# A change to a kernel

A Trainium2 kernel in raw Bass. Each change is traced through the code before it is run; then its result is given, and at the end why.

## The inputs

From the reference program:

~~~python
D_MODEL = 1024
BATCH = 1
SEQ = 512
DEPTH = 2
CHUNK = 64
N_META = 16
Q_BLOCK = 128
EPS = 1e-5
N_A_LAYERS = DEPTH // 2
N_B_LAYERS = DEPTH - N_A_LAYERS
DIFF_HEAD_DIM = 64
DIFF_HEADS = D_MODEL // (2 * DIFF_HEAD_DIM)
DIFF_V_DIM = 2 * DIFF_HEAD_DIM
ROPE_THETA = 500000.0
ROT_DIM = DIFF_HEAD_DIM // 4
MLA_HEADS = D_MODEL // 64
MLA_NOPE = 64
MLA_ROPE = 32
MLA_V = 64
Q_LORA = 3 * D_MODEL // 8
KV_LORA = D_MODEL // 4
MLA_ROPE_THETA = 10000.0
D_FF = 128 * ((8 * D_MODEL // 3 + 127) // 128)
CONV_W = 3
DEPTH_2 = 1
CONV_WIDTH = D_MODEL
CONV_K = 3
HEAD_DIM = 64
N_Q_HEADS = 8
N_KV_HEADS = 2
GQA_GROUP = N_Q_HEADS // N_KV_HEADS
WINDOW = 128
BLOCK = WINDOW
ROPE_THETA_2 = 10000.0
Q_WIDTH = N_Q_HEADS * HEAD_DIM
KV_WIDTH = N_KV_HEADS * HEAD_DIM
D_FF_2 = 2816
FFN_CONV_K = 3
IN_SIZES = (CONV_WIDTH, CONV_WIDTH, CONV_WIDTH, Q_WIDTH, KV_WIDTH, KV_WIDTH, D_MODEL, D_MODEL)
IN_WIDTH = sum(IN_SIZES)
IN_SPLITS = tuple(int(c) for c in np.cumsum(IN_SIZES)[:-1])
def setup_inputs(seed=0):
    out = dict(first_inputs(seed))
    for name, value in second_inputs(seed + 1).items():
        if name != "x":
            out[name + "_2"] = value
    return out
def setup_inputs(seed=0):
    import zlib
    import numpy as np
    out = dict(_drawn_inputs(seed))
    spreads = {}
    factors = {'kv_norm': 8.0,
     'kv_a_norm': 8.0,
     'b_attn_norm': 8.0,
     'b_q_a_norm': 8.0,
     'ffn_conv_b': 7.058,
     'norm_mix_w_2': 2.924,
     'b_attn_out_2': 44.136,
     'sinks_2': 43.346,
     'norm_ffn_w_2': 13.546,
     'ffn_conv_b_2': 18.775,
     'norm_final_w_2': 8.3,
     'b_in_2': 3.637}
    for name, (base, spread) in spreads.items():
        noise = np.random.default_rng([zlib.crc32(name.encode()), seed]).standard_normal(out[name].shape)
        drawn = base * np.exp(spread * noise) if base else spread * noise
        out[name] = __import__('jax').numpy.asarray(drawn.astype(out[name].dtype))
    for name, factor in factors.items():
        out[name] = (out[name] * factor).astype(out[name].dtype)
    return out
~~~

## The kernel

This version passes the check below. Parts that the changes do not touch are left out, as marked.

~~~python
from contextlib import ExitStack
import numpy as np
import concourse.bass as bass
from concourse import mybir
F32 = mybir.dt.float32
F32R = mybir.dt.float32r
I32 = mybir.dt.int32
ALU = mybir.AluOpType
ACT = mybir.ActivationFunctionType
AX = mybir.AxisListType
P = 128
D = 1024
KD = D // P
META = 16
SEQ = 512
T1 = META + SEQ
T2 = SEQ
T3 = SEQ + 4
CH = T1 // 2
HEADS_A = 8
HEADS_B = 16
PAIRS = HEADS_B // 2
NOPE, ROPE = 64, 32
QB = 96
KKV = 2
KQ = 3
# ... lines 27 to 35 left out
J_A = 0
J_WO = J_A + 4 * HEADS_A
# ... lines 38 to 50 left out
TL_WO = 0
# ... lines 52 to 69 left out
N_A, N_SUB, N_F0, N_DD, N_KV, N_KQ, N_BO, N_FIN1, N_MIX, N_F2, N_FIN2 = 0, 1, 9, 10, 11, 12, 13, 14, 15, 16, 17
ACC = {N_F0: 1, N_DD: 10, N_KV: 19, N_KQ: 20, N_BO: 22, N_FIN1: 31, N_MIX: 40, N_F2: 49, N_FIN2: 58}
SQ = {N_A: 0, N_SUB: 8, N_F0: 16, N_DD: 24, N_KV: 32, N_KQ: 34, N_BO: 37, N_FIN1: 45, N_MIX: 53, N_F2: 61, N_FIN2: 69}
X_A, X_F0, X_KV, X_CKV, X_CQ, X_F1, X_C, X_AO, X_F2 = 0, 8, 16, 24, 26, 29, 37, 45, 49
G_WO, G_F0, G_DQ, G_BO, G_F1, G_CO, G_MX, G_F2 = 0, 8, 30, 38, 46, 68, 76, 84
# ... lines 75 to 131 left out
def wait(eng, semaphore, value):
    if not isinstance(value, int) or value > 0:
        eng.wait_ge(semaphore, value)
def program(nc, x_t, stream, params, positions, out):
    tabs_dram = nc.inline_tensor(rotary_tables(), "rotary_tables").ap()
    consts_dram = nc.inline_tensor(shape_constants(), "shape_constants").ap()
    with ExitStack() as ctx:
        def sb(name, shape, dt=F32):
            return ctx.enter_context(nc.sbuf_tensor(name, shape, dt))
        def sem(name):
            return ctx.enter_context(nc.semaphore(name))
# ... lines 143 to 148 left out
        g_hi = sb("g_hi", [P, KD, T1], F32R)
        g_lo = sb("g_lo", [P, KD, T1], F32R)
        par = sb("par", [P, NPAR])
        cst = sb("cst", [P, 3 * P + 2])
        ones = sb("ones", [P, P])
        small = sb("small", [P, 128])
        acc = sb("acc", [P, T1])
        r = sb("r", [P, T1])
        sq = sb("sq", [P, 2, T1])
# ... lines 158 to 170 left out
        o_buf = carve(KD * T1).rearrange("p (k t) -> p k t", k=KD)
# ... lines 172 to 174 left out
        cos_r = carve(T1)
        sin_r = carve(T1)
# ... lines 177 to 237 left out
        sums = small[:, 8:16]
# ... lines 239 to 242 left out
        sub_gain = small[:, 32:33]
# ... lines 244 to 257 left out
        ps = ctx.enter_context(nc.psum_tensor("ps", [P, 8, 512], F32))
# ... lines 259 to 270 left out
        chunk_taken = sem("chunk_taken")
# ... lines 272 to 291 left out
        sq_ready = sem("sq_ready")
        acc_step = sem("acc_step")
        ss_ready = sem("ss_ready")
        ln_done = sem("ln_done")
        r_ready = sem("r_ready")
        xh_done = sem("xh_done")
        x_ready = sem("x_ready")
        gh_done = sem("gh_done")
        g_ready = sem("g_ready")
# ... lines 301 to 306 left out
        qk_ready = sem("qk_ready")
# ... lines 308 to 312 left out
        exp_done = sem("exp_done")
# ... lines 314 to 318 left out
        o_taken = sem("o_taken")
        sub_step = sem("sub_step")
# ... lines 321 to 385 left out
        def output_b(h, idx):
            rows = slice(64 * (idx % 2), 64 * (idx % 2) + 64)
            nq = unit(idx)[1]
            bank = (2, 2, 3, 3, 3)[idx] if h + 1 < HEADS_B else (4, 4, 7, 7, 7)[idx]
            return ps[rows, bank, 0:P] if idx < 4 else ps[rows, bank, P:P + nq]
# ... lines 391 to 398 left out
        def piece_end(piece):
            if closes_half(piece):
                return half_done, J_P + half_of(piece) + 1
            n = PIECES.index(piece)
# ... lines 403 to 407 left out
        def _(sp):
# ... lines 409 to 417 left out
            with sp.Fori(0, HALVES // 4 - 1) as i:
# ... lines 419 to 429 left out
        def _(pool):
            def lo_part(j, i=0):
                pool.wait_ge(hi_ready, j + 1 + 4 * i)
                wait(pool, half_done, j - 3 + 4 * i)
                for c in range(0, HW, HW // LO_CUTS):
                    cols = slice(c, c + HW // LO_CUTS)
                    last = nc.gpsimd.tensor_tensor(w_lo[:, j % 4, cols], w_raw[:, j % 4, cols],
                                                   w_hi[:, j % 4, cols].bitcast(F32), ALU.subtract)
# ... lines 438 to 443 left out
            with pool.Fori(0, HALVES // 4 - 1) as i:
# ... lines 445 to 450 left out
            for m, c in ((0, 0), (0, 256), (1, 0)):
                hm = h[:, m, META + c:META + c + 256]
                nc.gpsimd.tensor_tensor(hm, hm, acc[:, c:c + 256], ALU.mult).then_inc(fin_pool, 1)
        @block.tensor
        def _(pe):
            def passes(out_ap, j, b, xh, xl, k, cols, first, last):
                s, c = j % 4, slice(b * P, (b + 1) * P)
                nc.tensor.matmul(out_ap, w_hi[:, s, c], xh[:, k, cols], start=first, stop=False)
                nc.tensor.matmul(out_ap, w_hi[:, s, c], xl[:, k, cols], start=False, stop=False)
                return nc.tensor.matmul(out_ap, w_lo[:, s, c], xh[:, k, cols], start=False, stop=last)
            def tile(j, tl, blocks, xh, xl, T, ready, i=0):
                pe.wait_ge(lo_ready, j + 1 + 4 * i)
                wait(pe, tile_taken, tl - 1 + 4 * i)
                for bank, t0, n in chunks(T):
                    for b in range(blocks):
                        if ready and not bank:
                            pe.wait_ge(ready[0], ready[1] + b + 1)
# ... lines 468 to 480 stand in the diff
            def tile_pair(j, tl, blocks, xh, xl, T, ready, begun=False):
                if not begun:
                    for m in range(2):
                        for n in range(len(chunks(T))):
                            pair_blocks(j, tl, m, n, blocks, xh, xl, T, ready)
                pe.wait_ge(ready[0], ready[1] + blocks)
                for m in range(2):
                    for bank, t0, n in chunks(T):
                        last = passes(ps[:, 2 * ((j + m) % 2) + bank, 0:n], j + m, blocks - 1, xh, xl, blocks - 1,
                                      slice(t0, t0 + n), False, True)
                    last.then_inc(half_done, 1)
            def tiles(j, tl, n, blocks, xh, xl, T, ready, after_first=None, paired=False, begun=False):
                done = 0
                if paired:
                    tile_pair(j, tl, blocks, xh, xl, T, ready, begun)
                    done = 2
                if after_first:
                    tile(j, tl, blocks, xh, xl, T, ready)
                    after_first()
                    done = 1
                turns = (n - done) // 4
                if turns > 1 and tl > 1:
                    with pe.Fori(0, turns) as i:
                        for m in range(4):
                            tile(j + done + m, tl + done + m, blocks, xh, xl, T, ready, i)
# ... lines 506 to 514 stand in the diff
            def ffn(j, tl, x0, g0, T, norm):
                for n, g in enumerate(GROUPS):
                    tiles(j, tl, 2 * g, KD, x_hi, x_lo, T, (x_ready, x0),
                          None if n else lambda: norm_sum(ACC[norm] + 9, T))
                    j, tl = j + 2 * g, tl + 2 * g
                    tiles(j, tl, KD, g, g_hi, g_lo, T, (g_ready, g0), paired=True)
                    j, tl, g0 = j + KD, tl + KD, g0 + g
            def first_sum(k):
                pe.wait_ge(sq_ready, k + 1)
                for bank, t0, n in chunks(T1):
                    last = nc.tensor.matmul(ps[:, 6 + bank, 0:n], ones[:, :], o_buf[:, k, t0:t0 + n],
# ... lines 526 to 534 stand in the diff
                        pe.wait_ge(lo_ready, J_A + 4 * hd + b // 6 + 1)
                    if isinstance(hd, int) and hd == 0 and p == 0:
                        pe.wait_ge(x_ready, X_A + k + 1)
                    last = passes(ps[:, c, 0:CH], J_A + b // 6, b % 6, x_hi, x_lo, k,
                                  slice(c * CH, c * CH + CH), k == 0, k == KD - 1)
                    if isinstance(hd, int) and hd == 0 and p == 0 and k < KD - 3:
                        first_sum(k + 3)
                    if c and (b % 6 == 5):
                        last.then_inc(half_done, 1)
                if p < 5:
                    last.then_inc(chunk_done, 1)
            def scores(hd, turn, idx):
                t, nq, q0 = unit(idx)
                if idx == 0:
                    pe.wait_ge(qk_ready, 2 * hd + 2)
                wait(pe, exp_done, 5 * hd + idx)
# ... lines 551 to 559 left out
            def transposes(hd, turn, idx):
# ... lines 561 to 565 left out
                if idx == 0:
                    pe.wait_ge(v_ready, hd + 1)
                    wait(pe, o_taken, u)
# ... lines 569 to 571 left out
                bank, c = (6, t * P) if t < 4 else (7, 0)
                last = nc.tensor.transpose(ps[:, bank, c:c + P], pb[:, 0:P], ident)
                last.then_inc(t_done, 1)
            def values(hd, turn, idx):
                t, nq, _ = unit(idx)
                u = 5 * hd + idx
                up, par_ = (turn + idx) % 2, turn % 2
                pe.wait_ge(pt_ready, u + 1)
                wait(pe, o_taken, u)
                o = ps[:, 7, P:P + nq]
                for b in range(t):
                    nc.tensor.matmul(o, v_tok[:, par_, b * P:b * P + P], pt[:, up, b * P:b * P + nq],
                                     start=b == 0, stop=False)
                nc.tensor.matmul(o, v_meta[:, par_, 0:P], pt_meta[:, up, 0:nq],
                                 start=t == 0, stop=True).then_inc(pv_done, 1)
            def value_transposes(hd, par_):
                pe.wait_ge(chunk_taken, 6 * hd + 6)
                wait(pe, pt_ready, 5 * hd)
                wait(pe, o_taken, 5 * hd)
# ... lines 591 to 593 left out
            def value_group(n):
                b, c = divmod(n, 2)
                t0, nt = (META + P * b, P) if b < 4 else (0, META)
                cols = slice(512 * c, 512 * c + 512)
                wait(pe, v_group_taken, n - 1)
                for k in range(KKV):
                    s, o = (J_B + k) % 4, ps[0:nt, 4 + n % 2, :]
                    nc.tensor.matmul(o, x_hi[:, k, t0:t0 + nt], w_hi[:, s, cols], start=k == 0, stop=False)
                    nc.tensor.matmul(o, x_lo[:, k, t0:t0 + nt], w_hi[:, s, cols], start=False, stop=False)
                    last = nc.tensor.matmul(o, x_hi[:, k, t0:t0 + nt], w_lo[:, s, cols], start=False, stop=k == KKV - 1)
# ... lines 604 to 607 left out
            def piece_b(piece):
                kind, j = piece[0], J_P + half_of(piece)
                wait(pe, piece_taken, PIECES.index(piece))
                pe.wait_ge(lo_ready, j + 1)
                pe.wait_ge(x_ready, X_CKV + (KKV if kind == "k" else KKV + KQ))
                n, b0, k0 = {"k": (KKV, 0, 0), "q": (KQ, KKV, KKV), "r": (KQ, KKV + KQ, KKV)}[kind]
                for c in range(2):
                    for k in range(n):
                        last = passes(ps[:, c, 0:CH], j, b0 + k, x_hi, x_lo, k0 + k, slice(c * CH, c * CH + CH),
                                      k == 0, k == n - 1)
                last.then_inc(piece_end(piece)[0], 1)
# ... lines 619 to 634 left out
            def transposes_b(h, idx):
                t, pb, dst = 4 - idx, prob_b[idx], transposed_b(idx)
                pe.wait_ge(p_ready_b, 5 * h + idx + 1)
                wait(pe, pt_ready_b, 5 * h + (1 if idx > 1 else 0))
                for b in range(t):
                    nc.tensor.transpose(dst[:, b * P:b * P + P], pb[:, META + b * P:META + b * P + P], ident)
                nc.tensor.transpose(dst[:, t * P:t * P + P], pb[:, 0:P], ident).then_inc(t_done_b, 1)
# ... lines 642 to 656 left out
            def head_b(h):
                more = h + 1 < HEADS_B
                def output_blocks(m, n):
                    pair_blocks(J_BO, TL_BO, m, n, KD, g_hi, g_lo, T3, (g_ready, G_BO))
# ... lines 661 to 663 left out
                if h == HEADS_B - 2:
                    fills = [None, lambda: output_blocks(0, 0)]
                elif not more:
                    fills = [lambda: output_blocks(0, 1), lambda: output_blocks(1, 0)]
                fills += [None] * (2 - len(fills))
                transposes_b(h, 0), transposes_b(h, 1)
                if more:
# ... lines 671 to 675 left out
                if more:
                    for idx in range(2, 5):
                        scores_of_b(h + 1, idx)
                for idx in range(2, 5):
                    transposes_b(h, idx)
                values_of_b(h, 0, 1).then_inc(pv_done_b, 2)
                if fills[1]:
                    fills[1]()
                values_of_b(h, 2, 3)
# ... lines 685 to 712 stand in the diff
            for k in range(3):
                first_sum(k)
            for p in range(6):
                piece_a(0, p)
# ... lines 717 to 732 stand in the diff
                tile(J_DD + m, TL_DD + m, KD, xh, xl, T1, ready)
                if m == 0:
                    norm_sum(ACC[N_DD] + 9, T1)
                if m == 2:
                    norm_sum(ACC[N_KV] + 1, T1)
            pe.wait_ge(lo_ready, J_B + KKV)
# ... lines 739 to 741 left out
            norm_sum(ACC[N_KQ] + 2, T1)
# ... lines 743 to 756 left out
            tiles(J_BO, TL_BO, KD, KD, g_hi, g_lo, T3, (g_ready, G_BO), paired=True, begun=True)
            ffn(J_F1, TL_F1, X_F1, G_F1, T3, N_BO)
            for m in range(TILES_C):
                tile(J_C + m, TL_C + m, KD, x_hi, x_lo, T2, (x_ready, X_C))
                if m == 0:
                    norm_sum(ACC[N_FIN1] + 17, T2)
                    norm_sum(ACC[N_FIN1] + 18, T2, acc2, bank0=7)
# ... lines 764 to 802 left out
            tiles(J_CO, TL_CO, KD, KD, g_hi, g_lo, T2, (g_ready, G_CO), paired=True)
            tiles(J_AO, TL_AO, KD, 4, x_hi, x_lo, T2, (x_ready, X_AO), paired=True)
            tiles(J_MX, TL_MX, KD, KD, g_hi, g_lo, T2, (g_ready, G_MX), paired=True)
            ffn(J_F2, TL_F2, X_F2, G_F2, T2, N_F2)
            pe.wait_ge(acc_step, ACC[N_FIN2] + KD)
            nc.tensor.matmul(ps[:, 6, 0:T2], ones[:, :], acc[:, 0:T2], start=True, stop=False)
            pe.wait_ge(sq_ready, SQ[N_FIN2] + KD)
            nc.tensor.matmul(ps[:, 6, 0:T2], ones[:, :], sq[:, 1, 0:T2], start=False, stop=True).then_inc(ss_ready, 1)
        @block.vector
        def _(dve):
            V = nc.vector
            def square_sum(m, norm, T, i=0):
                dve.wait_ge(sq_ready, SQ[norm] + m + 1 + 4 * i)
                dve.wait_ge(acc_step, ACC[norm] + m + 1 + 4 * i)
                V.tensor_tensor(acc[:, 0:T], acc[:, 0:T], sq[:, m % 2, 0:T], ALU.add).then_inc(acc_step, 1)
            def clear_acc(norm):
                wait(dve, ss_ready, norm)
                V.memset(acc[:, :], 0.0).then_inc(acc_step, 1)
            def scaled_operand(m, gain, x0, T, i=0):
                g = par[:, bass.ds(PAR[gain] + m + 4 * i, 1)] if not isinstance(i, int) else pcol(gain, m)
                operand(m, h[:, m + 4 * i, tok(T)], g, x0, T, i)
            def operand(m, hm, g, x0, T, i=0):
                V.tensor_scalar(x_hi[:, m + 4 * i, 0:T], hm, g, None, ALU.mult).then_inc(xh_done, 1)
                dve.wait_ge(xh_done, x0 + m + 1 + 4 * i)
                V.scalar_tensor_tensor(x_lo[:, m + 4 * i, 0:T], hm, g, x_hi[:, m + 4 * i, 0:T].bitcast(F32),
                                       ALU.mult, ALU.subtract).then_inc(x_ready, 1)
            def parts(src, hi, lo, done, count, ready):
                V.tensor_copy(hi, src).then_inc(done, 1)
                dve.wait_ge(done, count + 1)
                V.tensor_tensor(lo, src, hi.bitcast(F32), ALU.subtract).then_inc(ready, 1)
            def residual(j, tl, T, norm=None, gain=None, x0=0, Tn=None):
                Tn = Tn or T
                if norm is not None:
                    clear_acc(norm)
                if norm == N_FIN2:
                    for m in range(KD):
# ... lines 839 to 841 left out
                        if m < KD - 1:
                            square_sum(m, norm, Tn)
                    return
                with dve.Fori(0, KD // 4) as i:
                    for m in range(4):
# ... lines 847 to 849 left out
                        if norm is not None:
# ... lines 851 to 853 left out
                            square_sum(m, norm, Tn, i)
            def ffn_pair(j, tl, jj, f, layer, g0, T, i=0):
                pair = FF * layer + f
                def tap(k):
                    o = PAR[f"conv{layer}"] + FF * k + f
                    return par[:, o:o + 1] if isinstance(i, int) else par[:, bass.ds(o + 2 * i, 1)]
# ... lines 860 to 873 left out
                dve.wait_ge(g_ready, g0 + 2 * i)
# ... lines 875 to 879 left out
            def last_residual1(j, tl, T):
                steps, squares = ACC[N_FIN1], SQ[N_FIN1]
                clear_acc(N_FIN1)
                V.memset(acc2, 0.0).then_inc(acc_step, 1)
                for m in range(KD):
# ... lines 885 to 889 left out
                    for n, (total, part) in enumerate(((acc[:, 0:T2], sq[:, m % 2, 0:T2]), (acc2, sq2[:, m % 2, :]))):
                        dve.wait_ge(sq_ready, squares + 2 * m + n + 1)
                        dve.wait_ge(acc_step, steps + 2 + 2 * m + n)
                        V.tensor_tensor(total, total, part, ALU.add).then_inc(acc_step, 1)
            def angle_steps():
                def turn_rest(src, dst, quarter):
                    return [
# ... lines 897 to 903 left out
                        lambda: V.tensor_scalar(dst, dst, 3.1415925, -3.1415925, ALU.min, ALU.max)]
# ... lines 905 to 907 left out
            def first_residual1(j, tl, T):
                steps = angle_steps()
                dve.wait_ge(pos_loaded, 16)
                for m in range(KD):
# ... lines 912 to 914 left out
                    for n in range(3 * m, min(3 * m + 3, len(steps))):
                        wait(dve, ang_step, n)
                        steps[n]().then_inc(ang_step, 1)
            def ffn(j, tl, layer, g0, T, norm, norm_next, gain=None, x0=0, Tn=None):
                f = 0
                V.memset(a_pad[:, 0:2], 0.0).then_inc(hid_step, 1)
                dve.wait_ge(r_ready, norm + 1)
                for n, g in enumerate(GROUPS):
                    with dve.Fori(0, g // 2) as i:
# ... lines 924 to 928 left out
                    elif n < len(GROUPS) - 1:
# ... lines 930 to 934 left out
                    elif layer == 1:
# ... lines 936 to 939 left out
            def rotate(rows, cols, dst, steps):
                V.tensor_tensor(swapped[rows, cols], swapped[rows, cols], sin_r[rows, cols], ALU.mult).then_inc(rot_step, 1)
                dve.wait_ge(rot_step, steps + 1)
                V.tensor_tensor(dst, dst, swapped[rows, cols], ALU.add).then_inc(qk_ready, 1)
            def piece_a(hd, par_, p):
                m, c = divmod(p, 2)
                cols = slice(c * CH, c * CH + CH)
                if p < 5:
                    dve.wait_ge(chunk_done, 5 * hd + p + 1)
                else:
                    dve.wait_ge(half_done, J_A + 4 * hd + 4)
                src = ps[:, c, 0:CH]
                if m == 2:
                    V.tensor_tensor(vt_buf[:, cols], src, r[:, cols], ALU.mult).then_inc(chunk_taken, 1)
                    return
                dst = (k_buf, q_buf)[m]
                if not c:
                    wait(dve, qk_ready, 2 * hd + m)
                V.tensor_tensor(dst[:, par_, cols], src, cos_r[:, cols], ALU.mult).then_inc(rot_step, 1)
                V.stream_shuffle(swapped[:, cols], src, SWAP8).then_inc(chunk_taken, 1)
                if c:
                    dve.wait_ge(chunk_taken, 6 * hd + p + 1)
                    dve.wait_ge(rot_step, 6 * hd + 3 * m + 2)
                    rotate(slice(0, P), slice(0, T1), dst[:, par_, :], 6 * hd + 3 * m + 2)
# ... lines 964 to 974 left out
            def combine(hd, turn, idx):
                t, nq, _ = unit(idx)
                u, slot, nk = 5 * hd + idx, prob_slot(turn, idx), META + P * t
                dve.wait_ge(exp_done, u + 1)
                rec = recips[0:nq, slot:slot + 2]
                V.reciprocal(rec, sums[0:nq, slot:slot + 2]).then_inc(comb_step, 1)
# ... lines 981 to 987 left out
            def take_output(hd, turn, idx):
                t, nq, q0 = unit(idx)
                dve.wait_ge(pv_done, 5 * hd + idx + 1)
                V.tensor_copy(o_buf[:, hd, q0:q0 + nq], ps[:, 7, P:P + nq]).then_inc(o_taken, 1)
# ... lines 992 to 1012 left out
            def output_parts(p):
                dve.wait_ge(o_taken_b, 10 * p + 10)
                parts(o_b[:, p % 2, tok(T3)], g_hi[:, p, 0:T3], g_lo[:, p, 0:T3], gh_done, G_BO + p, g_ready)
            def rotate_queries(g):
                src = ps[:, 0:2, 0:CH]
                dve.wait_ge(*piece_end(("r", g)))
                wait(dve, rope_placed, 4 * g)
                V.stream_shuffle(cut(swapped[:, :], T1), src, SWAP16).then_inc(rope_step, 1)
                V.tensor_tensor(cut(rot_b, T1), src, cut(cos_t[:, :], T1), ALU.mult).then_inc(piece_taken, 1)
# ... lines 1022 to 1026 left out
            def head_b(h):
                more = h + 1 < HEADS_B
# ... lines 1029 to 1032 left out
                if more:
                    maximum_b(h + 1, 0), maximum_b(h + 1, 1)
                if h and h % 2 == 0:
                    output_parts(h // 2 - 1)
                if h % 4 == 2 and h + 2 < HEADS_B:
                    rotate_queries((h + 2) // 4)
                if more:
                    scale_b(h + 1, (0, 1))
# ... lines 1041 to 1067 stand in the diff
                nxt(piece_a, 5)
# ... lines 1069 to 1075 stand in the diff
            V.tensor_tensor(gain_c, par[:, PAR["final_norm"]:PAR["final_norm"] + KD],
                            par[:, PAR["norm_mix"]:PAR["norm_mix"] + KD], ALU.mult).then_inc(gain_c_made, 1)
            dve.wait_ge(gain_c_made, 1)
            V.memset(acc[:, :], 0.0).then_inc(acc_step, 1)
            for m in range(KD):
                dve.wait_ge(x_loaded[m // 2], 16)
                scaled_operand(m, "a_attn_norm", X_A, T1)
# ... lines 1083 to 1087 left out
            V.tensor_scalar(sub_gain, pcol("a_sub"), 1.0 - LAM_INIT, None, ALU.mult).then_inc(lam_step, 1)
            dve.wait_ge(lam_exp_done, 1)
            V.scalar_tensor_tensor(neg_lam, lam_exp[:, 1:2], -LAM_INIT, lam_exp[:, 0:1], ALU.add,
                                   ALU.subtract).then_inc(lam_step, 1)
            dve.wait_ge(tab_loaded, 32)
            dve.wait_ge(r_ready, N_A + 1)
            V.tensor_tensor(cos_r, cos_t, r[:, :], ALU.mult).then_inc(tabs_made, 1)
            V.tensor_tensor(sin_r, sin_t, r[:, :], ALU.mult).then_inc(tabs_made, 1)
            dve.wait_ge(tabs_made, 2)
            dve.wait_ge(lam_step, 4)
# ... lines 1098 to 1111 stand in the diff
            def query_operand(m):
                g = pcol("b_attn_norm", m)
                V.tensor_scalar(g_hi[:, m, :], h[:, m, :], g, None, ALU.mult).then_inc(gh_done, 1)
                dve.wait_ge(gh_done, G_DQ + m + 1)
                V.scalar_tensor_tensor(g_lo[:, m, :], h[:, m, :], g, g_hi[:, m, :].bitcast(F32), ALU.mult,
                                       ALU.subtract).then_inc(g_ready, 1)
            rope = slice(NOPE, QB)
# ... lines 1119 to 1122 left out
            def norm_latent(i, gain, rms, sem_value, count):
                dve.wait_ge(r_ready, sem_value)
# ... lines 1125 to 1127 left out
                parts(latent[:, i, :], x_hi[:, i, :], x_lo[:, i, :], xh_done, X_CKV + count, x_ready)
            for m in range(4):
                query_operand(m)
            dve.wait_ge(r_ready, N_DD + 1)
# ... lines 1132 to 1134 left out
            wait(dve, ss_ready, N_KV)
            dve.wait_ge(sq_ready, SQ[N_KV] + 2)
            V.tensor_tensor(acc[:, :], sq[:, 0, :], sq[:, 1, :], ALU.add).then_inc(acc_step, 1)
# ... lines 1138 to 1159 left out
            wait(dve, ss_ready, N_KQ)
            dve.wait_ge(sq_ready, SQ[N_KQ] + 2)
            V.tensor_tensor(acc[:, :], sq[:, 0, :], sq[:, 1, :], ALU.add).then_inc(acc_step, 1)
            dve.wait_ge(sq_ready, SQ[N_KQ] + 3)
            dve.wait_ge(acc_step, ACC[N_KQ] + 1)
            V.tensor_tensor(acc[:, :], acc[:, :], sq[:, 0, :], ALU.add).then_inc(acc_step, 1)
# ... lines 1166 to 1179 left out
            dve.wait_ge(r_ready, N_FIN1 + 1)
            dve.wait_ge(ss_ready, N_MIX + 1)
# ... lines 1182 to 1184 left out
            dve.wait_ge(r_ready, N_MIX + 1)
# ... lines 1186 to 1189 left out
            def rotate2(m):
# ... lines 1191 to 1202 left out
                for g in range(2):
                    src = slice(64 * g, 64 * g + 64)
                    for e in range(2):
                        last = V.tensor_tensor(k2[64 * e:64 * e + 64, g, :], cc_val[src, :], swapped2[src, :], ALU.add)
                last.then_inc(k2q2_ready, 1)
            def mix(jj, cx):
# ... lines 1209 to 1218 left out
                else:
                    dve.wait_ge(y_ready, 9 + 3 * jj)
                    dve.wait_ge(g_ready, G_CO + jj)
                    V.tensor_tensor(mix_val, mix_conv, cb_val, ALU.mult).then_inc(mix_step, 1)
                    dve.wait_ge(mix_step, 4 * jj + 4)
                    parts(mix_val, g_hi[:, jj, 0:T2], g_lo[:, jj, 0:T2], gh_done, G_CO + jj, g_ready)
# ... lines 1225 to 1283 left out
            for g in range(4):
                parts(o2[:, g, :], x_hi[:, g, 0:T2], x_lo[:, g, 0:T2], xh_done, X_AO + g, x_ready)
            dve.wait_ge(y_ready, TILES_C)
            with dve.Fori(0, KD // 4) as i:
# ... lines 1288 to 1292 left out
            for m in range(KD):
# ... lines 1294 to 1297 left out
                dve.wait_ge(g_ready, G_MX + m)
                V.tensor_tensor(mix_val, y_val[:, m % 2, :], gates[:, m, :], ALU.add).then_inc(merge_step, 1)
                dve.wait_ge(merge_step, m + 1)
                parts(mix_val, g_hi[:, m, 0:T2], g_lo[:, m, 0:T2], gh_done, G_MX + m, g_ready)
# ... lines 1302 to 1304 left out
            dve.wait_ge(r_ready, N_FIN2 + 1)
# ... lines 1306 to 1313 left out
        def _(act):
# ... lines 1315 to 1321 left out
            def hi_part(j, i=0, stride=4):
                if isinstance(j, int) and j >= HALVES:
                    return
                act.wait_ge(raw_loaded[j % 4], 16 * (j // 4 + 1) + 4 * stride * i)
                wait(act, half_done, j - 3 + stride * i)
                A.activation(w_hi[:, j % 4, :], w_raw[:, j % 4, :], ACT.Copy).then_inc(hi_ready, 1)
            def square(src, k, sq0, taken, steps, T, i=0):
                act.wait_ge(*taken)
                wait(act, *steps)
                A.activation(sq[:, k % 2, 0:T], src, ACT.Square).then_inc(sq_ready, 1)
            def inverse_rms(norm, features, T, dst, bank0=6, mean=None, last=False):
                if mean is None:
                    act.wait_ge(ss_ready, norm + 1)
                    src = ps[:, bank0, 0:T2] if T == T2 else ps[:, bank0:bank0 + 2, 0:T // 2]
                else:
                    act.wait_ge(factor_step, 2)
                    src = mean
                A.activation(cut(dst[:, 0:T], T), src, ACT.Ln, bias=eps, scale=1.0 / features).then_inc(ln_done, 1)
                act.wait_ge(ln_done, norm + 1)
                A.activation(ps[:, 7, 0:T] if last else dst[:, 0:T], dst[:, 0:T], ACT.Exp,
                             scale=-0.5).then_inc(r_ready, 1)
            def residual(j, tl, T, norm=None):
                if j + KD + 3 <= HALVES:
                    with act.Fori(0, KD // 4) as i:
                        for m in range(4):
                            hi_part(j + m + 3, i)
                            if norm is not None:
                                square(h[:, m + 4 * i, tok(T)], m, SQ[norm], (tile_taken, tl + m + 1 + 4 * i),
                                       (acc_step, ACC[norm] + m + 4 * i), T)
                else:
                    for m in range(KD):
                        hi_part(j + m + 3)
                        square(h[:, m, tok(T)], m, SQ[norm], (tile_taken, tl + m + 1), (acc_step, ACC[norm] + m), T)
# ... lines 1355 to 1357 left out
            def last_residual1(j, tl):
                for m in range(KD):
                    hi_part(j + m + 3)
                    act.wait_ge(tile_taken, tl + m + 1)
                    act.wait_ge(acc_step, ACC[N_FIN1] + max(2 * m, 2))
                    hm = h[:, m, META:T1]
                    A.activation(sq[:, m % 2, 0:T2], hm, ACT.Square).then_inc(sq_ready, 1)
                    A.activation(sq2[:, m % 2, :], hm, ACT.Square, scale=pcol("final_norm", m)).then_inc(sq_ready, 1)
            def ffn(j, tl, layer, T, norm, norm_next, Tn=None):
                f, pair0 = 0, FF * layer
                for n, g in enumerate(GROUPS):
                    if n == 0:
                        inverse_rms(norm, D, T, r)
                        act.wait_ge(hid_step, pair0 + layer + 1)
                    with act.Fori(0, g // 2) as i:
# ... lines 1373 to 1396 left out
            def exps(hd, turn, idx):
# ... lines 1398 to 1401 left out
                for m in range(2):
                    b, c = s_base(idx, m), slot + m
                    last = A.activation(prob_of(c)[0:nq, 0:nk], flat[0:nq, b:b + nk], ACT.Exp,
                                        bias=neg_max[0:nq, c:c + 1], accum_out=sums[0:nq, c:c + 1])
                last.then_inc(exp_done, 1)
            def take_transposed(hd, turn, idx):
# ... lines 1408 to 1410 left out
                wait(act, pv_done, u - 1)
                if t:
                    A.activation(pt[:, up, 0:t * P], ps[:, 6, 0:t * P], ACT.Copy)
                bank, c = (6, t * P) if t < 4 else (7, 0)
                A.activation(pt_meta[0:META, up, 0:nq], ps[0:META, bank, c:c + nq], ACT.Copy).then_inc(pt_ready, 1)
            def take_values(hd, par_):
# ... lines 1417 to 1431 stand in the diff
                    if idx < 4:
                        exps(hd, par_, idx + 1)
                        if more:
# ... lines 1435 to 1446 stand in the diff
                nt = P if b < 4 else META
                act.wait_ge(*((v_group_done, n + 1) if n < 9 else (half_done, J_P)))
                if n == 8:
                    act.wait_ge(zeros_set, 1)
                A.activation(v_block(b)[0:nt, 512 * c:512 * c + 512], ps[0:nt, 4 + n % 2, :],
                             ACT.Copy).then_inc(v_group_taken, 1)
            def take_piece(piece):
                kind, p = piece
                buf = k_b if kind == "k" else q_b
                act.wait_ge(*piece_end(piece))
# ... lines 1457 to 1482 left out
            def head_b(h):
                more = h + 1 < HEADS_B
                take_transposed_b(h, 0), take_transposed_b(h, 1)
                if more:
                    exps_b(h + 1, 0), exps_b(h + 1, 1)
                take_rest_b(h)
                pieces = [p for p in pieces_in(h) if p[0] != "r"]
                if pieces and h % 4 != 2:
                    take_piece(pieces[0])
                if more:
# ... lines 1493 to 1496 left out
                if pieces and h % 4 == 2:
                    take_piece(pieces[0])
                if h % 4 == 2 and h + 2 < HEADS_B:
                    place_rope(h + 3)
                if h % 4 == 3 and more:
# ... lines 1502 to 1504 left out
                elif h % 2 == 0 and h < 14:
# ... lines 1506 to 1508 left out
            for m in range(KD):
                act.wait_ge(x_loaded[m // 2], 16)
                A.activation(o_buf[:, m, :], h[:, m, :], ACT.Square).then_inc(sq_ready, 1)
# ... lines 1512 to 1514 left out
            act.wait_ge(lam_step, 2)
            A.activation(lam_exp, lam_dot, ACT.Exp).then_inc(lam_exp_done, 1)
            inverse_rms(N_A, D, T1, r)
            for j in range(3, 7):
                hi_part(j)
            act.wait_ge(blocks_clear, 1)
# ... lines 1521 to 1539 stand in the diff
            inverse_rms(N_DD, D, T1, r)
            for m, k in ((0, 0), (1, 1), (2, None), (3, 2), (4, 3), (5, 4)):
                if m:
                    hi_part(J_DD + m + 3)
                if k is not None:
                    norm = N_KV if k < KKV else N_KQ
                    kk = k if k < KKV else k - KKV
                    free = ACC[N_KV] if k < KKV else ACC[N_KQ] + (kk == 2)
                    square(latent[:, k, :], kk, 0, (tile_taken, TL_DD + m + 1), (acc_step, free), T1)
                if m == 2:
                    inverse_rms(N_KV, KKV * P, T1, r_lat)
            for n in range(3):
                take_group(n)
            inverse_rms(N_KQ, KQ * P, T1, r)
# ... lines 1554 to 1579 left out
            for m in range(TILES_C):
                hi_part(J_C + m + 3)
                if m == 0:
                    inverse_rms(N_FIN1, D, T2, r)
                    inverse_rms(N_MIX, D, T2, r2, mean=mean2)
# ... lines 1585 to 1603 left out
                if m == 0:
                    dst = cc_val
                elif m == 1:
                    dst = vt2
                elif m < 6:
                    dst = q2[:, m - 2, :]
                elif jj < KD:
                    dst = (cc_val, cx_val, cb_val)[part]
# ... lines 1612 to 1614 left out
                else:
                    dst, func = gates[:, m - 6 - 3 * KD, :], ACT.Sigmoid
                act.wait_ge(tile_taken, TL_C + m + 1)
                A.activation(dst, y_val[:, m % 2, :], func, bias=pcol("b_in", m)).then_inc(y_ready, 1)
# ... lines 1619 to 1628 left out
            inverse_rms(N_FIN2, D, T2, r, last=True)
            A.activation(acc[:, 0:T2], r[:, 0:T2], ACT.Exp, scale=-0.5).then_inc(r_copied, 1)
def pack_half(*blocks):
    out = np.zeros((P, HW), np.float32)
    for n, b in enumerate(blocks):
        out[:b.shape[0], n * P:n * P + b.shape[1]] = b
    return out
def column_tiles(w, cols=None):
    rows = w.shape[0] // P
    return [pack_half(*(w[k * P:(k + 1) * P, c:c + P] for k in range(rows)))
            for c in (range(0, w.shape[1], P) if cols is None else cols)]
# ... lines 1640 to 1659 left out
def weight_stream(i):
    qkv = i["a_w_qkv"][0]
    halves = []
    for hd in range(HEADS_A):
        blocks = [qkv[k * P:(k + 1) * P, D * part + P * hd:D * part + P * hd + P]
                  for part in (1, 0, 2) for k in range(KD)]
        halves += [pack_half(*blocks[6 * n:6 * n + 6]) for n in range(4)]
# ... lines 1667 to 1676 left out
    for p in range(PAIRS):
        parts = [keys[:, 2 * p:2 * p + 2], queries[:, 2 * p:2 * p + 2, 0:NOPE]]
# ... lines 1679 to 1729 left out
~~~

## The check

Each version is built for the chip and then run in the instruction-level simulator with its race detector on. The run must end, and the outputs must be finite and agree with the reference within bounds. A version can fail by a data race, a semaphore race, a deadlock, NaN or inf, wrong values, a read of memory that it has not written, or a refusal by the build. The simulator fills memory that was never written with NaN and refuses most reads of bytes that still belong to an earlier tile.

## Change 1, to the kernel above

~~~diff
--- before.py
+++ after.py
@@ -468,13 +468,13 @@
                         last = passes(ps[:, 2 * (j % 2) + bank, 0:n], j, b, xh, xl, b, slice(t0, t0 + n),
                                       b == 0, b == blocks - 1)
                 last.then_inc(half_done, 1)
-            def pair_blocks(j, tl, m, n, blocks, xh, xl, T, ready):
+            def pair_blocks(j, tl, m, n, blocks, xh, xl, T, ready, b0=0, b1=KD):
                 bank, t0, width = chunks(T)[n]
-                if not n:
+                if not n and not b0:
                     pe.wait_ge(lo_ready, j + m + 1)
                     wait(pe, tile_taken, tl + m - 1)
-                for b in range(blocks - 1):
-                    if not m and not n:
+                for b in range(b0, min(b1, blocks - 1)):
+                    if not m:
                         pe.wait_ge(ready[0], ready[1] + b + 1)
                     passes(ps[:, 2 * ((j + m) % 2) + bank, 0:width], j + m, b, xh, xl, b, slice(t0, t0 + width),
                            b == 0, False)
@@ -506,9 +506,10 @@
                     done += 4 * turns
                 for m in range(done, n):
                     tile(j + m, tl + m, blocks, xh, xl, T, ready)
-            def norm_sum(steps, T, src=acc, semaphore=acc_step, bank0=6):
+            def norm_sum(steps, T, src=acc, semaphore=acc_step, bank0=6, pieces=0):
                 pe.wait_ge(semaphore, steps)
                 for bank, t0, n in chunks(T):
+                    wait(pe, chunk_taken, pieces + bank if not isinstance(pieces, int) or pieces else 0)
                     last = nc.tensor.matmul(ps[:, bank0 + bank, 0:n], ones[:, :], src[:, t0:t0 + n],
                                             start=True, stop=True)
                 last.then_inc(ss_ready, 1)
@@ -526,9 +527,11 @@
                                             start=k == 0, stop=k == KD - 1)
                 if k == KD - 1:
                     last.then_inc(ss_ready, 1)
-            def piece_a(hd, p):
+            def piece_a(hd, p, summed=None):
                 m, c = divmod(p, 2)
                 wait(pe, chunk_taken, 6 * hd + p - 1)
+                if p == 0 and summed is not None:
+                    pe.wait_ge(ln_done, N_SUB + summed + 1)
                 for k in range(KD):
                     b = KD * m + k
                     if not c and (k == 0 or b % 6 == 0):
@@ -685,28 +688,35 @@
                 values_of_b(h, 4).then_inc(pv_done_b, 3)
                 if not more:
                     output_blocks(1, 1)
-            def sub_sum(n, bank0):
-                pe.wait_ge(r_ready, N_SUB + n - (bank0 > 0))
-                norm_sum(SQ[N_SUB] + n + 1, T1, sq[:, n % 2, :], sq_ready, bank0)
-            def head_a(hd, par_, more=True):
+            def sub_sum(n, par_, bank0=0, pieces=0):
+                pe.wait_ge(r_ready, N_SUB + n)
+                norm_sum(SQ[N_SUB] + n + 1, T1, sq[:, par_, :], sq_ready, bank0, pieces)
+            def output_blocks(m, n, b0, b1):
+                pair_blocks(J_WO, TL_WO, m, n, KD, g_hi, g_lo, T1, (g_ready, G_WO), b0, b1)
+            def head_a(hd, par_, more=True, sums=True, before=True):
                 def step(f, idx):
                     f(hd, par_, idx)
-                def piece(p):
-                    if more:
-                        piece_a(hd + 1, p)
-                    elif p != 4:
-                        sub_sum(min(p, 4), 0)
                 for idx in range(5):
                     if idx < 4:
                         step(scores, idx + 1)
                     elif more:
                         scores(hd + 1, 1 - par_, 0)
                     step(transposes, idx)
-                    piece((0, 1, 2, 3, 5)[idx])
+                    if more:
+                        piece_a(hd + 1, (0, 1, 2, 3, 5)[idx], hd - 2 if before else None)
+                    elif idx == 0:
+                        sub_sum(HEADS_A - 2, 1 - par_)
+                    elif idx < 3:
+                        pe.wait_ge(ln_done, N_SUB + HEADS_A - 1)
+                        output_blocks(0, idx - 1, 0, 5)
+                    elif idx == 3:
+                        output_blocks(0, 0, 5, 6), output_blocks(0, 1, 5, 6)
                     step(values, idx)
-                    if idx == 3:
-                        piece(4)
+                    if more and idx == 3:
+                        piece_a(hd + 1, 4)
                 if more:
+                    if sums:
+                        sub_sum(hd - 1, 1 - par_, 0, 6 * hd + 11)
                     value_transposes(hd + 1, 1 - par_)
             pe.wait_ge(consts_set, 1)
             pe.wait_ge(cst_loaded, 16)
@@ -717,16 +727,19 @@
             scores(0, 0, 0)
             pe.wait_ge(blocks_clear, 1)
             value_transposes(0, 0)
-            head_a(0, 0)
-            with pe.Fori(0, (HEADS_A - 2) // 2) as i:
+            head_a(0, 0, sums=False, before=False)
+            head_a(1, 1, before=False)
+            with pe.Fori(0, (HEADS_A - 4) // 2) as i:
                 for n in range(2):
-                    head_a(2 * i + 1 + n, (1 + n) % 2)
+                    head_a(2 * i + 2 + n, n)
+            head_a(HEADS_A - 2, 0)
             pe.wait_ge(chunk_taken, 6 * HEADS_A)
             head_a(HEADS_A - 1, 1, more=False)
             pe.wait_ge(o_taken, 5 * HEADS_A)
-            for n in range(5, HEADS_A):
-                sub_sum(n, 4 + 2 * (n % 2 == 0))
-            tiles(J_WO, TL_WO, KD, KD, g_hi, g_lo, T1, (g_ready, G_WO), paired=True)
+            output_blocks(0, 0, 6, 7), output_blocks(0, 1, 6, 7)
+            sub_sum(HEADS_A - 1, 1, 4)
+            output_blocks(1, 0, 0, 7), output_blocks(1, 1, 0, 7)
+            tiles(J_WO, TL_WO, KD, KD, g_hi, g_lo, T1, (g_ready, G_WO), paired=True, begun=True)
             ffn(J_F0, TL_F0, X_F0, G_F0, T1, N_F0)
             for m in range(6):
                 xh, xl, ready = (x_hi, x_lo, (x_ready, X_KV)) if m < 3 else (g_hi, g_lo, (g_ready, G_DQ))
@@ -1041,27 +1054,30 @@
                     for idx in range(2, 5):
                         maximum_b(h + 1, idx)
                 take_output_b(h, 0), take_output_b(h, 1)
-            def sub_norm(n):
+            def sub_scale(n):
                 dve.wait_ge(r_ready, N_SUB + n + 1)
-                V.scalar_tensor_tensor(o_buf[:, n, :], o_buf[:, n, :], sub_gain, (cos_r, sin_r)[n % 2],
+                V.scalar_tensor_tensor(o_buf[:, n, :], o_buf[:, n, :], sub_gain, acc[:, :],
                                        ALU.mult, ALU.mult).then_inc(sub_step, 1)
+            def sub_hi(n):
                 dve.wait_ge(sub_step, n + 1)
-                parts(o_buf[:, n, :], g_hi[:, n, :], g_lo[:, n, :], gh_done, G_WO + n, g_ready)
-            def head_a(hd, par_, more=True):
+                V.tensor_copy(g_hi[:, n, :], o_buf[:, n, :]).then_inc(gh_done, 1)
+            def sub_lo(n):
+                dve.wait_ge(gh_done, G_WO + n + 1)
+                V.tensor_tensor(g_lo[:, n, :], o_buf[:, n, :], g_hi[:, n, :].bitcast(F32),
+                                ALU.subtract).then_inc(g_ready, 1)
+            def head_a(hd, par_, more=True, norms=True):
                 def nxt(f, *a):
                     if more:
                         f(hd + 1, 1 - par_, *a)
-                def sub_norm_of(n):
-                    if not more:
-                        sub_norm(n)
                 for idx in range(4):
                     maximum(hd, par_, idx + 1)
-                    if idx:
-                        sub_norm_of(idx - 1)
+                    if norms and idx < 3:
+                        (sub_scale, sub_hi, sub_lo)[idx](hd - 2)
                     combine(hd, par_, idx + 1)
                     nxt(piece_a, idx)
                     take_output(hd, par_, idx)
-                sub_norm_of(3)
+                    if not more and idx > 1:
+                        (sub_scale, sub_hi)[idx - 2](hd - 1)
                 nxt(piece_a, 4)
                 if more:
                     maximum(hd + 1, 1 - par_, 0)
@@ -1069,7 +1085,6 @@
                 take_output(hd, par_, 4)
                 if more:
                     combine(hd + 1, 1 - par_, 0)
-                sub_norm_of(4)
             V.memset(ones[:, :], 1.0)
             V.memset(eps, EPS).then_inc(consts_set, 1)
             dve.wait_ge(par_loaded, 16)
@@ -1098,14 +1113,16 @@
             for p in range(6):
                 piece_a(0, 0, p)
             maximum(0, 0, 0), combine(0, 0, 0)
-            head_a(0, 0)
-            with dve.Fori(0, (HEADS_A - 2) // 2) as i:
+            head_a(0, 0, norms=False)
+            head_a(1, 1, norms=False)
+            with dve.Fori(0, (HEADS_A - 4) // 2) as i:
                 for n in range(2):
-                    head_a(2 * i + 1 + n, (1 + n) % 2)
+                    head_a(2 * i + 2 + n, n)
+            head_a(HEADS_A - 2, 0)
             head_a(HEADS_A - 1, 1, more=False)
+            sub_lo(HEADS_A - 2)
             dve.wait_ge(o_taken, 5 * HEADS_A)
-            for n in range(5, HEADS_A):
-                sub_norm(n)
+            sub_scale(HEADS_A - 1), sub_hi(HEADS_A - 1), sub_lo(HEADS_A - 1)
             residual(J_WO, TL_WO, T1, N_F0, "ffn_norm0", X_F0)
             ffn(J_F0, TL_F0, 0, G_F0, T1, N_F0, N_DD, "kv_norm", X_KV)
             dve.wait_ge(half_done, J_DD)
@@ -1417,15 +1434,18 @@
                 act.wait_ge(vt_done, hd + 1)
                 A.activation(v_tok[:, par_, :], ps[:, 6, :], ACT.Copy)
                 A.activation(v_meta[0:META, par_, :], ps[0:META, 7, 0:P], ACT.Copy).then_inc(v_ready, 1)
-            def sub_square(n):
-                square(o_buf[:, n, :], n, 0, (o_taken, 5 * n + 5), (ss_ready, N_SUB + n - 1), T1)
-            def sub_rms(n):
-                wait(act, sub_step, n - 1)
-                inverse_rms(N_SUB + n, P, T1, (cos_r, sin_r)[n % 2], 0 if n < 5 else 4 + 2 * (n % 2 == 0))
+            def sub_square(n, par_):
+                square(o_buf[:, n, :], par_, 0, (o_taken, 5 * n + 5), (ss_ready, N_SUB + n - 1), T1)
+            def sub_rms(n, bank0=0):
+                wait(act, sub_step, n)
+                inverse_rms(N_SUB + n, P, T1, acc, bank0)
             def head_a(hd, par_, j, i=0, more=True):
+                sums = not isinstance(hd, int) or hd
                 def hi_next(n):
                     if more:
                         hi_part(j + 3 + n, i, 8)
+                if not more:
+                    sub_square(hd - 1, 1 - par_)
                 for idx in range(5):
                     if idx == 4 or not more:
                         take_transposed(hd, par_, idx)
@@ -1435,12 +1455,16 @@
                             take_transposed(hd, par_, idx)
                     elif more:
                         exps(hd + 1, 1 - par_, 0)
-                    if not more:
-                        sub_rms(idx)
-                        sub_square(idx + 2)
+                    if sums and idx == 0:
+                        if more:
+                            sub_square(hd - 1, 1 - par_)
+                        else:
+                            sub_rms(hd - 1)
                     if idx != 1:
                         hi_next((0, None, 1, 2, 3)[idx])
                 if more:
+                    if sums:
+                        sub_rms(hd - 1)
                     take_values(hd + 1, 1 - par_)
             def take_group(n):
                 b, c = divmod(n, 2)
@@ -1521,19 +1545,17 @@
             exps(0, 0, 0)
             take_values(0, 0)
             head_a(0, 0, 4)
-            with act.Fori(0, (HEADS_A - 2) // 2) as i:
+            head_a(1, 1, 8)
+            with act.Fori(0, (HEADS_A - 4) // 2) as i:
                 for n in range(2):
-                    head_a(2 * i + 1 + n, (1 + n) % 2, 8 + 4 * n, i)
-            act.wait_ge(qk_ready, 2 * HEADS_A)
-            sub_square(0), sub_square(1)
+                    head_a(2 * i + 2 + n, n, 12 + 4 * n, i)
+            head_a(HEADS_A - 2, 0, 28)
             head_a(HEADS_A - 1, 1, 0, more=False)
             act.wait_ge(tabs_made, 2)
             act.dma_start(cos_t, tabs_dram[2]).then_inc(tab2_loaded, 16)
             act.dma_start(sin_t, tabs_dram[3]).then_inc(tab2_loaded, 16)
-            for n in range(5, HEADS_A):
-                if n + 2 < HEADS_A:
-                    sub_square(n + 2)
-                sub_rms(n)
+            sub_square(HEADS_A - 1, 1)
+            sub_rms(HEADS_A - 1, 4)
             residual(J_WO, TL_WO, T1, N_F0)
             ffn(J_F0, TL_F0, 0, T1, N_F0, N_DD)
             hi_part(J_DD + 3)
~~~

### Trace

1. Hunks in order.
 - `pair_blocks`: gains `b0`, `b1`; the `ready` wait now also covers n = 1.
 - `norm_sum`: a per-bank wait on `chunk_taken`.
 - PE `piece_a`: a `ln_done` wait at p = 0.
 - PE `sub_sum`, `output_blocks`, `head_a`: sums move into each head on banks 0 and 1; head 7 starts the output projection there.
 - PE driver: heads 0, 1, loop over 2..5, then 6, 7; `sub_sum(7)` on banks 4 and 5; `begun=True`.
 - DVE: `sub_norm` splits into `sub_scale`, `sub_hi`, `sub_lo`; the factor moves from `cos_r`/`sin_r` to `acc`; `g_hi`/`g_lo` are written from head 2 on.
 - ACT: `sub_square`/`sub_rms` per head; weight indices 8, 12+4n, 28; the `qk_ready` wait is removed.

2. Trips and parity. `(HEADS_A - 4) // 2` is 2, so the loop covers heads 2, 3, 4, 5 with turn n = 0, 1, 0, 1; head 6 has turn 0 and head 7 turn 1. ACT: head 1 has j = 8, the loop 12 and 16, then 20 and 24 through stride 8, and head 6 has 28. `hi_part` thus covers 31..34 in head 6, and `residual` continues at 35. Same sequence as the old 8+4n over three trips.

3. Is `sq` overwritten before its sum? `sub_square(hd - 1, 1 - par_)` uses slot (hd-1)%2 and waits for `ss_ready` at `N_SUB + n - 1` = n. The sums finished then are N_A and sub 0..n-2, so the last reader of that slot is finished. `o_taken` 5n+5 covers all five units of head n. `sq_ready` reaches 8+n+1, which is what `SQ[N_SUB] + n + 1` asks. Closed.

4. Are banks 0 and 1 free for the sum at the end of head hd? `pieces = 6 * hd + 11`. DVE increments `chunk_taken` once per piece, so piece 4 of head hd+1 gives 6hd+11 (bank 0) and piece 5 gives 6hd+12 (bank 1). For hd = 1 these are 17 and 18. The matmul on bank 0 may run while DVE reads bank 1, a different bank, which the Trainium skill's PSUM page allows. The previous reader, Ln of sub n-1, is covered by `pe.wait_ge(r_ready, N_SUB + n)`: value n+1 counts N_A and sub 0..n-1.

5. Can the next projection overwrite the sum before Ln reads it? `piece_a(hd + 1, 0, hd - 2)` waits for `ln_done` at `N_SUB + hd - 1` = hd, that is N_A plus sub 0..hd-2, and sub hd-2 was the sum at the end of head hd-1. Head 2 asks for 2, head 6 for 6. Heads 0 and 1 pass None, and no sum preceded their pieces. Ln reads both banks in one instruction, so piece 1 is covered too.

6. `acc` as factor. ACT's `wait(act, sub_step, n)` in `sub_rms(n)` requires `sub_scale(n-1)` to be finished before Ln overwrites `acc`. DVE's `sub_scale(n)` waits for `r_ready` n+2, which is after Exp of sub n. The early memset of `acc` precedes DVE work that ACT waits for. The later `clear_acc(N_F0)` waits for `ss_ready` 9, and before it `sub_hi(7)` waited for `sub_step` 8, so the reader is finished. `acc_step` is still 1, then 2, matching `ACC[N_F0]` = 1.

7. Cycle in a middle head, hd = 3. ACT: exps(3,1), `sub_square(2)` needing `o_taken` 15 (DVE head 2), the rest of the head including `exps(4,0)` and the last `hi_part`, then `sub_rms(2)`. That needs `sub_step` 2 (`sub_scale(1)` at DVE head 3, idx 0) and `ss_ready` 4 (PE end of head 3). `sub_scale(1)` needs `r_ready` 3 from ACT head 2. PE's sum needs `sq_ready` 11 and `chunk_taken` 30; DVE's piece 5 of head 4 needs only PE work of idx 4 and `maximum(4, 0)`. `values(3,4)` needs `take_transposed(3,4)`, issued on ACT before `sub_rms(2)`. `value_transposes(4)` waits on nothing from `sub_rms`. No cycle.

8. Head 1: `sub_square(0)` has `ss_ready` 0 and skips; `sub_rms(0)` has `sub_step` 0 and skips. `norms=False` leaves `sub_scale(0)` for head 2, where `r_ready` 2 has been signalled from ACT head 1.

9. Head 7. ACT issues `sub_square(6, 0)` first, on `o_taken` 35 from DVE head 6. PE idx 0 runs `sub_sum(6, 0)`: `r_ready` 7 from `sub_rms(5)`, `sq_ready` 15, `chunk_taken` 48 waited for before the head. ACT idx 0 `sub_rms(6)` waits for `sub_step` 6; DVE runs `sub_scale(5)` at idx 0 before `combine(7, 1)`. `exps(7, 1)` is already issued ahead of `sub_rms(6)`, so neither side starves.

10. Projection inside head 7. PE idx 1 waits for `ln_done` 8 (N_A plus sub 0..6), then writes bank 0; idx 2 writes bank 1. J_WO = 32, so m = 0 uses banks 0 and 1 and slot 0. `lo_ready` 33 is awaited; `hi_part(32)` was issued in ACT head 6. `g_ready` up to 5 comes from `sub_lo(0..4)` in DVE heads 2..6. At idx 3 block 5 needs `g_ready` 6; `sub_lo(5)` is at DVE idx 2 after `maximum(7, 3)`, whose scores PE issued at idx 2. No cycle.

11. Block coverage. m = 0: 0..4, 5, 6 on both banks, with start only at b = 0; m = 1: 0..6. `tile_pair` with `begun` adds block 7 with stop and `half_done`. In between, PE writes other banks, so the open groups keep their bits. m = 1 has no g wait, but it follows m = 0's wait for `g_ready` 7 on PE and needs no more. For the other callers `min(KD, blocks - 1)` equals `blocks - 1` when blocks ≤ 8, which eight 128-column blocks per half bound.

12. Tail. DVE: `sub_scale(6)` at idx 2, `sub_hi(6)` at idx 3, `sub_lo(6)` after the head and before the `o_taken` 40 wait, so PE's block 6 is fed. `sub_sum(7, 1, 4)` waits for `r_ready` 8 and `sq_ready` 16. Banks 2..5 had score readers; `o_taken` 40 follows every exp and maximum. `inverse_rms(8, ..., 4)` reads `ps[:, 4:6, 0:264]`, matching. `ss_ready` ends at 9.

13. Removed `act.wait_ge(qk_ready, 16)`: it guarded writes to `cos_r`/`sin_r`, which ACT no longer makes. The table loads into `cos_t`/`sin_t` keep `tabs_made` 2 and stand after head 7.

14. Operands. Dynamic middle indices with `bitcast(F32)` already occur for `x_hi`; `acc` is SBUF fp32 of T1 columns, legal in `scalar_tensor_tensor`. The local `sums` in ACT `head_a` does not reach `exps`, which reads the outer name.

15. Could early writes to `g_hi`/`g_lo`, `sq` or `acc` hit storage live in heads 2..6? The printed lines make each a separate `sb` tensor; the carve source and the other users are left out, so this remains the residual doubt.

16. Weighing: no fault follows from the printed lines. The riskiest new access is the sum in banks 0 and 1 between projections, closed before by `pieces + bank` and after by `pe.wait_ge(ln_done, N_SUB + summed + 1)`. The forecast is a pass.

Verdict before the run: it passes the check (chance of passing: 85 in 100).

### Result

The version passed the check. It also gave the right result on a Trainium2 chip.

## Why change 1 passed

A near version deadlocked:

~~~text
DeadlockException: Deadlock detected!
simulate(): machine quiescent with 19 timeline(s) still parked — deadlock:
  core 0 I-13761: parked on SemWait { wait: SyncWait { sync_type: semaphore, id: 164, ant_name: Some("pv_done"), wait_mode: sem_ge_imm, wait_value: Some(36), wait_reg: None }, receive_overhead_ns: 7 }
  core 0 I-1755: parked on SemWait { wait: SyncWait { sync_type: semaphore, id: 159, ant_name: Some("exp_done"), wait_mode: sem_ge_imm, wait_value: Some(41), wait_reg: None }, receive_overhead_ns: 12 }
[cut]
~~~

From that version to this one (the hunks that bear on the fault; 7 others are left out):

~~~diff
--- before.py
+++ after.py
@@ -507,8 +507,9 @@
                 for m in range(done, n):
                     tile(j + m, tl + m, blocks, xh, xl, T, ready)
-            def norm_sum(steps, T, src=acc, semaphore=acc_step, bank0=6, stride=1):
+            def norm_sum(steps, T, src=acc, semaphore=acc_step, bank0=6, pieces=0):
                 pe.wait_ge(semaphore, steps)
                 for bank, t0, n in chunks(T):
-                    last = nc.tensor.matmul(ps[:, bank0 + stride * bank, 0:n], ones[:, :], src[:, t0:t0 + n],
+                    wait(pe, chunk_taken, pieces + bank if not isinstance(pieces, int) or pieces else 0)
+                    last = nc.tensor.matmul(ps[:, bank0 + bank, 0:n], ones[:, :], src[:, t0:t0 + n],
                                             start=True, stop=True)
                 last.then_inc(ss_ready, 1)
@@ -527,7 +528,9 @@
                 if k == KD - 1:
                     last.then_inc(ss_ready, 1)
-            def piece_a(hd, p):
+            def piece_a(hd, p, summed=None):
                 m, c = divmod(p, 2)
                 wait(pe, chunk_taken, 6 * hd + p - 1)
+                if p == 0 and summed is not None:
+                    pe.wait_ge(ln_done, N_SUB + summed + 1)
                 for k in range(KD):
                     b = KD * m + k
@@ -686,11 +689,10 @@
                 if not more:
                     output_blocks(1, 1)
-            def sub_sum(n, par_, bank0=2, stride=2):
+            def sub_sum(n, par_, bank0=0, pieces=0):
                 pe.wait_ge(r_ready, N_SUB + n)
-                pe.wait_ge(exp_done, 5 * n + 11 if bank0 == 2 else 5 * HEADS_A)
-                norm_sum(SQ[N_SUB] + n + 1, T1, sq[:, par_, :], sq_ready, bank0, stride)
+                norm_sum(SQ[N_SUB] + n + 1, T1, sq[:, par_, :], sq_ready, bank0, pieces)
             def output_blocks(m, n, b0, b1):
                 pair_blocks(J_WO, TL_WO, m, n, KD, g_hi, g_lo, T1, (g_ready, G_WO), b0, b1)
-            def head_a(hd, par_, more=True, sums=True):
+            def head_a(hd, par_, more=True, sums=True, before=True):
                 def step(f, idx):
                     f(hd, par_, idx)
@@ -702,12 +704,12 @@
                     step(transposes, idx)
                     if more:
-                        piece_a(hd + 1, (0, 1, 2, 3, 5)[idx])
+                        piece_a(hd + 1, (0, 1, 2, 3, 5)[idx], hd - 2 if before else None)
                     elif idx == 0:
-                        output_blocks(0, 0, 0, 5)
                         sub_sum(HEADS_A - 2, 1 - par_)
                     elif idx < 3:
-                        output_blocks(0, idx % 2, 0 if idx == 1 else 5, 5 if idx == 1 else 6)
+                        pe.wait_ge(ln_done, N_SUB + HEADS_A - 1)
+                        output_blocks(0, idx - 1, 0, 5)
                     elif idx == 3:
-                        output_blocks(0, 1, 5, 6)
+                        output_blocks(0, 0, 5, 6), output_blocks(0, 1, 5, 6)
                     step(values, idx)
                     if more and idx == 3:
@@ -715,5 +717,5 @@
                 if more:
                     if sums:
-                        sub_sum(hd - 1, 1 - par_)
+                        sub_sum(hd - 1, 1 - par_, 0, 6 * hd + 11)
                     value_transposes(hd + 1, 1 - par_)
             pe.wait_ge(consts_set, 1)
~~~

The new sums share banks 0 and 1 with the projection pieces, so each sum needs guards on both sides that can actually be met. In head hd, `pieces + bank` asks for `chunk_taken` 6hd+11 and 6hd+12. At hd = 6 that is 47 and 48, and eight heads of six pieces give exactly 48. In head hd, before the first piece of head hd+1, `pe.wait_ge(ln_done, N_SUB + summed + 1)` asks for hd, which covers the Ln that read the sum made at the end of head hd-1. Head 7 asks for 8 before `output_blocks(0, idx - 1, 0, 5)`, which equals N_A plus sub 0 to 6.

The near version put the sum on banks 2 and 4 behind `pe.wait_ge(exp_done, 5 * n + 11 if bank0 == 2 else 5 * HEADS_A)`. For `sub_sum(HEADS_A - 2, 1 - par_)` in head 7, n = 6 gives 41. `exps` increments once per unit, five units in eight heads, so `exp_done` ends at 40 and the wait can never be met. The message prints exactly 41 (I-1755, likely PE).

`values(7, 0)` stands behind that wait on PE, so `take_output(7, 1, 0)` parks on `pv_done` 5·7+0+1 = 36, likely I-13761. The rule, that a wait above the final count of a semaphore that is only incremented never ends, follows from the code and the message. The changed `sub_sum` has no `exp_done` wait.

The trace in hindsight. The forecast was right. Steps 4 and 5 decided the bank reuse, with reachable counts 6hd+11, 6hd+12 and hd. Steps 9 and 10 decided head 7, where the near version stuck: the sum now asks for `r_ready` 7 and `sq_ready` 15, behind the wait for `chunk_taken` 48 that stands before the head, and the projection for `ln_done` 8. Step 12's "Banks 2..5 had score readers" rested on left-out score lines, and step 7 on the left-out body of `maximum`. The simulator pass supports both, and settles step 15's doubt about other users of `g_hi`, `g_lo`, `sq` and `acc` for the simulated run. The chip result was right as well.

To carry over. When a sum moves into a per-head schedule and its bank guards are formulas in the head index, evaluate each formula at the last head and compare it with the semaphore's final count, then check that the next writer of the bank waits for the reader.
